# A change to a kernel

A Trainium2 kernel in raw Bass. Each change is traced through the code before it is run; then its result is given, and at the end why.

## The inputs

From the reference program:

~~~python
D_MODEL = 1024
BATCH = 1
SEQ = 512
DEPTH = 1
MEM_TOKENS = 256
D_FF = 2816
NORM_EPS = 1e-6
GDN_HEADS = 4
GDN_HEAD_DIM = 128
GDN_WIDTH = GDN_HEADS * GDN_HEAD_DIM
GDN_CONV = 4
GDN_CHUNK = 64
MOBA_HEADS = 4
MOBA_HEAD_DIM = 64
MOBA_WIDTH = MOBA_HEADS * MOBA_HEAD_DIM
MOBA_BLOCK = 256
MOBA_TOPK = 3
MOBA_Q_BLOCK = 128
MEM_HEADS = 4
MEM_HEAD_DIM = 64
MEM_WIDTH = MEM_HEADS * MEM_HEAD_DIM
D_MIX = GDN_WIDTH + MOBA_WIDTH + MEM_WIDTH
IN_SPLITS = (GDN_WIDTH, GDN_WIDTH, GDN_WIDTH, GDN_WIDTH, GDN_HEADS, GDN_HEADS,
             MOBA_WIDTH, MOBA_WIDTH, MOBA_WIDTH, MEM_WIDTH)
kernel_name = "hymba_gdn_moba_macaron_layer"
_drawn_inputs = setup_inputs
def setup_inputs(seed: int = 0) -> dict:
    key = jax.random.key(seed)
    ks = jax.random.split(key, 24)
    f32 = jnp.float32
    L = DEPTH
    d_in = sum(IN_SPLITS)
    def dense(k, fan_in, fan_out):
        return jax.random.normal(k, (L, fan_in, fan_out), f32) * fan_in ** -0.5
    def gain(k, n):
        return 1.0 + 0.02 * jax.random.normal(k, (L, n), f32)
    dt = jnp.exp(jax.random.uniform(ks[8], (L, GDN_HEADS), f32, math.log(1e-3), math.log(1e-1)))
    return {
        "x": jax.random.normal(ks[0], (BATCH, SEQ, D_MODEL), f32),
        "mem": jax.random.normal(ks[1], (BATCH, MEM_TOKENS, D_MODEL), f32),
        "ffn1_norm": gain(ks[2], D_MODEL),
        "ffn1_w_gate": dense(ks[3], D_MODEL, D_FF),
        "ffn1_w_up": dense(ks[4], D_MODEL, D_FF),
        "ffn1_w_down": dense(ks[5], D_FF, D_MODEL),
        "mix_norm": gain(ks[6], D_MODEL),
        "w_in": dense(ks[7], D_MODEL, d_in),
        "gdn_conv_w": jax.random.normal(ks[9], (L, GDN_CONV, 3 * GDN_WIDTH), f32) * GDN_CONV ** -0.5,
        "gdn_a_log": jnp.log(jax.random.uniform(ks[10], (L, GDN_HEADS), f32, 1.0, 16.0)),
        "gdn_dt_bias": dt + jnp.log(-jnp.expm1(-dt)),
        "gdn_out_norm": gain(ks[11], GDN_HEAD_DIM),
        "moba_q_norm": gain(ks[12], MOBA_HEAD_DIM),
        "moba_k_norm": gain(ks[13], MOBA_HEAD_DIM),
        "mem_norm": gain(ks[14], D_MODEL),
        "w_mem_kv": dense(ks[15], D_MODEL, 2 * MEM_WIDTH),
        "mem_q_norm": gain(ks[16], MEM_HEAD_DIM),
        "mem_k_norm": gain(ks[17], MEM_HEAD_DIM),
        "w_out": dense(ks[18], D_MIX, D_MODEL),
        "ffn2_norm": gain(ks[19], D_MODEL),
        "ffn2_w_gate": dense(ks[20], D_MODEL, D_FF),
        "ffn2_w_up": dense(ks[21], D_MODEL, D_FF),
        "ffn2_w_down": dense(ks[22], D_FF, D_MODEL),
    }
def setup_inputs(seed=0):
    import zlib
    import numpy as np
    out = dict(_drawn_inputs(seed))
    spreads = {}
    factors = {'ffn1_norm': 5.773,
     'mix_norm': 4.022,
     'gdn_out_norm': 20.352,
     'moba_q_norm': 196.241,
     'moba_k_norm': 144.86,
     'mem_norm': 32.981,
     'mem_q_norm': 27.458,
     'mem_k_norm': 33.616,
     'ffn2_norm': 34.517}
    for name, (base, spread) in spreads.items():
        noise = np.random.default_rng([zlib.crc32(name.encode()), seed]).standard_normal(out[name].shape)
        drawn = base * np.exp(spread * noise) if base else spread * noise
        out[name] = __import__('jax').numpy.asarray(drawn.astype(out[name].dtype))
    for name, factor in factors.items():
        out[name] = (out[name] * factor).astype(out[name].dtype)
    return out
~~~

## The kernel

This version passes the check below. Parts that the changes do not touch are left out, as marked.

~~~python
from contextlib import ExitStack
import concourse.bass as bass
from concourse import mybir
F32 = mybir.dt.float32
F32R = mybir.dt.float32r
ALU = mybir.AluOpType
ACT = mybir.ActivationFunctionType
AX = mybir.AxisListType
P = 128
T = 512
NC_ = T // P
D = 1024
KD = D // P
M = 256
MC = M // P
FG = 2816 // 256
# ... lines 17 to 28 left out
MV = 256 + 8
# ... lines 30 to 36 stand in the diff
HALF = T // 2
# ... lines 38 to 50 stand in the diff
C_REL = C_IDC + DH
# ... lines 52 to 62 left out
def build(nc, stream, fast_stream, x_in, mem_in, ab_in, small_in, const_in, out):
    with ExitStack() as ctx:
# ... lines 65 to 83 left out
        x, _, _ = place("x", [P, KD, T])
        ahi, a_hi0, _ = place("ahi", [P, KD, T], F32R)
        alo, a_lo0, _ = place("alo", [P, KD, T], F32R)
        raw, _, _ = place("raw", [P, RAW, 2048])
        whi, whi_at, _ = place("whi", [P, RING, 2048], F32R)
        wlo, wlo_at, _ = place("wlo", [P, RING, 2048], F32R)
        rbc, _, _ = place("rbc", [P, T])
        cst, _, _ = place("cst", [P, C_N])
        small, _, _ = place("small", [P, S_N])
        rtm, _, _ = place("rtm", [P, 3, NC_])
        rmem, _, _ = place("rmem", [P, 2, MC])
        msq_, _, _ = place("stat_mean", [P, 48])
        root, _, _ = place("stat_root", [P, 48])
        newt, _, _ = place("stat_newton", [P, 48])
        inv0, _, _ = place("stat_inv", [P, 48])
        rqk, _, _ = place("rqk", [P, 8, NC_])
        ratt, _, _ = place("ratt", [P, 6, NC_, 2])
        rmk, _, _ = place("rmk", [P, MC, H])
        gain_qk, _, _ = place("gain_qk", [P, 2])
        gates, _, _ = place("gates", [P, 16, 16])
        picks, _, _ = place("picks", [P, 4], F32R)
        columns_, columns_at, _ = place("columns", [P, P])
        column_parts, _, _ = place("column_parts", [P, 2, 16], F32R, at=columns_at)
        factor_parts, _, _ = place("factor_parts", [P, 2, 32], F32R, at=columns_at)
        rowmax, _, _ = place("rowmax", [P, 4])
        negmax, _, _ = place("negmax", [P, 4])
        rowsum, _, _ = place("rowsum", [P, 4])
        rowinv, _, _ = place("rowinv", [P, 4])
        cursor[0] = (cursor[0] + 255) // 256 * 256
        mid = cursor[0]
        qkv, _, _ = place("qkv", [P, 12, T])
        z, z_at, _ = place("z", [P, H, T])
        mq, _, _ = place("mq", [P, 2, T])
        mk, _, _ = place("mk", [P, 2, T])
        cq, cq_at, _ = place("cq", [P, 2, T])
        mv, _, _ = place("mv", [P, NC_, M])
        ck, _, _ = place("ck", [P, 2, M])
        cv, _, _ = place("cv", [P, MC, M])
        kt, kt_at, _ = place("kt", [P, NC_, H, P])
        pt, pt_at, _ = place("pt", [P, NC_, H, P])
        xt, xt_at, _ = place("xt", [P, NC_, H, P])
        dec, dec_at, _ = place("dec", [P, H, P])
        at_, at_at, _ = place("at", [P, 2, H, P])
        abr, _, _ = place("abr", [P, MV], at=dec_at)
        abhi, _, nxt = place("abhi", [P, MV], F32R, at=at_at)
        ablo, _, _ = place("ablo", [P, MV], F32R, at=nxt)
        _, spare, _ = place("spare", [P, T])
        top = cursor[0]
        assert top <= base + arena_bytes - 600, (top, base + arena_bytes)
        cin, _, nxt = place("cin", [P, 2, T + 4], at=kt_at)
        sqk, _, _ = place("sqk", [P, 4, T], at=xt_at)
        sqa, _, _ = place("sqa", [P, 4, T], at=z_at)
        blocks_, _, _ = place("blocks", [P, 2 * H, P], F32R, at=xt_at)
        blocks = blocks_[:, :, DH:P]
        pairs_pick, _, _ = place("pairs_pick", [P, 8, DH], F32R, at=z_at + 3 * T * 4)
        one = T * 4
        two = 2 * one
# ... lines 141 to 146 left out
        mem_ptr, _, _ = place("mem_ptr", [P, 2, MC, P], at=xt_at + two)
# ... lines 148 to 150 left out
        rsb, _, nxt = place("rsb", [P, H, P], at=a_lo0)
        vsb, _, nxt = place("vsb", [P, H, P], at=nxt)
        state, _, _ = place("state", [P, 2, H, P], at=nxt)
        gbuf, _, nxt = place("gbuf", [P, 2, T], at=mid)
        raw_gate, _, _ = place("raw_gate", [P, 2048], at=nxt)
        hhi, _, nxt = place("hhi", [P, 4, T], F32R, at=nxt)
        hlo, _, nxt2 = place("hlo", [P, 4, T], F32R, at=nxt)
        sqx, _, _ = place("sqx", [P, KD, T], at=z_at)
        memx, _, nxt = place("memx", [P, KD, M], at=kt_at)
        memhi, _, nxt = place("memhi", [P, KD, M], F32R, at=nxt)
        memlo, _, nxt = place("memlo", [P, KD, M], F32R, at=nxt)
        memsq, _, _ = place("memsq", [P, KD, M], at=cq_at)
        warm, _, _ = place("warm", [P, T], F32R, at=mid)
        msum, _, _ = place("msum", [P, M], at=at_at + 3 * M * 4)
        p6_at = nxt2
        mksq, _, nxt2 = place("mksq", [P, 2, M], at=nxt2)
        ck_rows, _, _ = place("ck_rows", [P, MC, M], at=spare)
        assert nxt2 <= z_at
        ahi2, _, _ = place("ahi2", [P, KD, T], F32R, at=kt_at)
        alo2, _, _ = place("alo2", [P, KD, T], F32R, at=z_at)
        sqx2, _, nxt2 = place("sqx2", [P, KD, T], at=mid + 2 * T * 4)
# ... lines 172 to 174 left out
        p6, _, nxt2 = place("p6", [P, 2, HALF], at=p6_at)
        u2, _, nxt2 = place("u2", [P, 2, HALF], at=nxt2)
        assert nxt2 <= z_at
        EIGHT = 2 * K2 * HALF * 4
# ... lines 179 to 183 left out
        raw_down = [place(f"raw_down{f}", [P, 2048], at=(kt_at + EIGHT, dec_at)[f])[0] for f in range(2)]
        sums = [[place(f"sums{f}_{g}", [P, 2048], at=(xt_at, xn_at[f])[g])[0] for g in range(2)] for f in range(2)]
        assert nxt <= top
        psum = [ctx.enter_context(nc.psum_tensor(f"bank{i}", [P, T], F32)) for i in range(8)]
# ... lines 188 to 211 left out
        def places(pos, n):
            while n:
                at = (PIECE // 128 + pos) % SLOTS
# ... lines 215 to 230 stand in the diff
            return {T_B11: x_block(f, 0, 0), T_1: tt[f][T_1][2][:], T_3: x_block(f, 0, 1), T_2: tt[f][T_2][2][:],
                    T_B21: x_block(f, 1, 0), T_4: tt[f][T_4][2][:], T_B22: x_block(f, 1, 1)}[j]
        def quarters(tiles, b, i):
            q = tiles[:, 2 * b:2 * b + 2, :].rearrange("p a (l t) -> p (a l) t", l=2)
            return q[:, 0::3, :] if i == 0 else q[:, 1:3, :]
        def two(i):
            return gbuf[:, i, :].rearrange("p (l t) -> p l t", l=2)
# ... lines 238 to 241 left out
        def gate(n, m=1):
# ... lines 243 to 257 left out
        w_hi, w_lo, w_used = sem("w_hi"), sem("w_lo"), sem("w_used")
        fast_in = [sem(f"fast_in{g}") for g in range(3)]
        xn_ready, t_sum, t_hi, t_lo, t2_lo = (sem(n) for n in ("xn_ready", "t_sum", "t_hi", "t_lo", "t2_lo"))
        s_ready, f_hi, f_lo, f_down_lo, f_used = (
            sem(n) for n in ("s_ready", "f_hi", "f_lo", "f_down_lo", "f_used"))
        four_done, p6_sb, c22_done, x_bank_done, y_bank_done, y_fixed = (
# ... lines 264 to 275 left out
        gate_done, gate_scaled, silu_done, up_done = (
            sem(n) for n in ("gate_done", "gate_scaled", "silu_done", "up_done"))
        silu_scaled, h_done, h_hi, h_lo = sem("silu_scaled"), sem("h_done"), sem("h_hi"), sem("h_lo")
# ... lines 279 to 337 left out
        def _(sp):
# ... lines 339 to 341 left out
            def unit(u):
# ... lines 343 to 354 left out
            sp.dma_start(cst[:, 0:C_LEV], const_in[:, 0:C_LEV]).then_inc(cst_in, 16)
            sp.dma_start(cst[:, C_SEL:C_N], const_in[:, C_SEL:C_N]).then_inc(cst_in, 16)
            sp.wait_ge(w_lo, 2)
            part(3, 0, 1024, half_in[1])
            part(3, 1024, 2048, raw_in[1])
            sp.wait_ge(w_hi, U_MEM + 1)
            unit(EARLY)
# ... lines 362 to 386 stand in the diff
                sp.wait_ge(w_lo, u + 1 - RAW)
                unit(u)
# ... lines 389 to 395 stand in the diff
            ffn_units(1)
            for d in range(KD - 1):
                sp.wait_ge(x_added, 2 * KD * FG - KD + d + 1)
                sp.dma_start(out[:, d, :], x[:, d, :]).then_inc(out_done, 16)
            d = KD - 1
            for c0, c1 in ((0, HALF), (HALF, T)):
                sp.wait_ge(x_added, 2 * KD * FG + (c0 > 0))
                sp.dma_start(out[:, d, c0:c1], x[:, d, c0:c1]).then_inc(out_done, 16)
            sp.wait_ge(out_done, 16 * (KD + 1))
        @block.gpsimd
        def _(pool):
            def split(u):
# ... lines 408 to 413 left out
                ins.then_inc(w_lo, 1)
            nc.gpsimd.memset(warm[:].bitcast(F32), 0.0).then_inc(warm_ready, 1)
            pool.wait_ge(w_lo, EARLY)
            def piece_low(f, i, q):
                g = (0, 0, 0, 0, 1, 1, 1, 1, 0, 0, 0, 1, 1, 1)[q]
# ... lines 419 to 431 stand in the diff
                            pool.wait_ge(t_hi, 7 * f + T_2 + 1)
                            pool.wait_ge(t_sum, 4 * f + 4)
# ... lines 434 to 441 stand in the diff
# ... lines 442 to 444 left out
            def masks(pair, l):
                if l == 0:
                    pool.wait_ge(at_ready, 4 * pair + 4)
                    if pair == 1:
                        pool.wait_ge(w_used, U_OUT)
# ... lines 450 to 481 left out
        def _(act):
            A = nc.scalar
            A.dma_start(small[:], small_in).then_inc(small_sem, 16)
# ... lines 485 to 491 stand in the diff
                    act.wait_ge(w_used, u + 1 - RING)
                A.activation(whi[:, u % RING, :], raw_unit(u), ACT.Copy).then_inc(w_hi, 1)
# ... lines 494 to 544 left out
            A.activation(abhi[:], abr[:], ACT.Copy).then_inc(ab_hi, 1)
# ... lines 546 to 548 left out
            for c in range(MC):
                A.activation(ck_rows[:, c, :], psum[4 + c][:, 0:M], ACT.Copy).then_inc(ck_raw, 1)
# ... lines 551 to 558 stand in the diff
                    act.wait_ge(h_done, 2 * FG * f + 2 * unit + a + 1)
                    if f == 0 and unit == 0 and a == 0:
                        act.wait_ge(w_lo, EARLY + 1)
                    A.activation(hhi[:, 2 * (unit % 2) + a, :], gbuf[:, a, :], ACT.Copy).then_inc(h_hi, 1)
            def t_high(f, j):
                if j == T_B11:
                    act.wait_ge(xn_ready, KD * f + K2)
                elif j in (T_1, T_3, T_2):
                    act.wait_ge(t_sum, 4 * f + j)
                elif j == T_4:
# ... lines 569 to 595 stand in the diff
                    act.wait_ge(f_used, USED * f + last - SLOTS + 2)
                whole = raw_of(f, g) if src == "raw" else sums[f][g][:]
                c0 = PIECE * at
                for ring_at, m in places(pos, n):
# ... lines 600 to 619 stand in the diff
                        pieces_high(f, i, 8, 2)
                        pieces_high(f, i, 10, 1)
# ... lines 622 to 630 stand in the diff
# ... lines 631 to 640 left out
                        if more:
                            pieces_high(f, i + 1, 1, 3)
                        fast_silu(f, i, 1)
                        if more:
# ... lines 645 to 655 stand in the diff
                        last_pieces(i, 1)
                        p6_copy(f, i, 1)
                        pieces_high(f, i + 1, 0, 1)
# ... lines 659 to 663 left out
            def ffn_start(f):
                v = U_SECOND[f]
                weight_hi(v + 1)
                silu_scaled_gate(f, 0)
                hidden_high(f, 0)
                weight_hi(v + 2)
                weight_hi(v + 3)
# ... lines 671 to 690 stand in the diff
# ... lines 691 to 695 left out
            def qk_row_copy(g):
                act.wait_ge(qk_rows, g + 1)
                A.activation(sqk[:, 0, :], psum[6][:], ACT.Copy).then_inc(qk_row_sb, 1)
# ... lines 699 to 958 left out
        def _(dve):
# ... lines 960 to 1076 left out
                                ALU.mult).then_inc(ck_ready, 1)
# ... lines 1078 to 1084 stand in the diff
                    product, r = psum[a], rbc
                    if n == 0:
                        dve.wait_ge(gate_out, a + 1)
# ... lines 1088 to 1098 stand in the diff
                    dve.wait_ge(silu_scaled, c + a + 1)
                    V.tensor_tensor(gbuf[:, a, :], psum[2 + a][:], gbuf[:, a, :], ALU.mult).then_inc(h_done, 1)
                if low:
                    hidden_low(f, unit)
            def hidden_low(f, unit):
                n, b = 2 * FG * f + 2 * unit, 2 * (unit % 2)
                for a in range(2):
                    dve.wait_ge(h_hi, n + a + 1)
                    V.tensor_tensor(hlo[:, b + a, :], gbuf[:, a, :], hhi[:, b + a, :].bitcast(F32),
                                    ALU.subtract).then_inc(h_lo, 1)
# ... lines 1109 to 1113 left out
            def t_total(f, j):
# ... lines 1115 to 1117 left out
                    a, b, n = x_block(f, 0, 0), x_block(f, 0, 1), n
# ... lines 1119 to 1125 stand in the diff
                if n:
                    dve.wait_ge(t_sum, n)
                V.tensor_tensor(t_source(f, j), a, b, ALU.subtract).then_inc(t_sum, 1)
            def t_low(f, j):
                dve.wait_ge(t_hi, 7 * f + j + 1)
                V.tensor_tensor(tt[f][j][1][:], t_source(f, j), tt[f][j][0][:].bitcast(F32),
# ... lines 1132 to 1140 stand in the diff
                link(V.tensor_tensor(s_[:, 0:2 * PIECE], r[:, PIECE:3 * PIECE], r[:, 2 * PIECE:4 * PIECE], ALU.add))
            def other_sums(f, i, g):
# ... lines 1143 to 1187 stand in the diff
                dve.wait_ge(down_done, before + (d + 1))
                V.scalar_tensor_tensor(out=x[:, d, :], in0=psum[4 + d % 4][:], scalar=0.5, in1=x[:, d, :],
                                       op0=ALU.mult, op1=ALU.add).then_inc(x_added, 1)
            def ffn(f):
                d0 = KD * FG * f
# ... lines 1193 to 1207 left out
                gate_scale(f, 1)
                t_total(f, T_1)
# ... lines 1210 to 1248 stand in the diff
                    if i == 0:
# ... lines 1250 to 1258 left out
                        ffn_add(before, 2)
                        ffn_add(before, 3)
                        weight_sums(f, 1, 1)
# ... lines 1262 to 1268 stand in the diff
                        fix(f, i, 0)
                        fix(f, i, 1)
                        ffn_add(before, 0)
# ... lines 1272 to 1725 left out
        def _(pe):
# ... lines 1727 to 1798 left out
            def down(u, b, free):
# ... lines 1800 to 1807 left out
            def fast_down(f, pos, b, free):
# ... lines 1809 to 1815 stand in the diff
                            out_bank = 4 + (d + 1) % 4
                            pe.wait_ge(x_added, free + d - 2)
                        for k in range(2):
                            (at, _), = places(pos + d // 4 * 2 + k, 1)
# ... lines 1820 to 1836 stand in the diff
                    for m, (a, b) in enumerate(((w[0], hi), (w[0], lo), (w[1], hi))):
                        ins = E.matmul(psum[bank][:, HALF * h:HALF * (h + 1)], a, b[:, k, :],
                                       start=start and k == 0 and m == 0, stop=k == K2 - 1 and m == 2,
                                       skip_group_check=True)
                        if k == 0 and m == 0:
                            ins.then_inc(f_used, 2 if fresh else 1)
                if done is not None:
# ... lines 1844 to 1857 stand in the diff
                pe.wait_ge(piece_hi, 1)
                pe.wait_ge(a_hi, 1)
                for (w, act_), (done, count) in zip(((whi, ahi), (wlo, ahi), (whi, alo)),
                                                    ((a_hi, 1), (piece_lo, 1), (a_lo, 1))):
                    pe.wait_ge(done, count)
# ... lines 1863 to 1879 left out
            def ffn(f, stage):
                n0, u0, d0 = 2 * FG * f, U_FFN[f], KD * FG * f
# ... lines 1882 to 1887 left out
                else:
# ... lines 1889 to 1896 left out
                    pe.wait_ge(w_lo, u0 + 2)
                    for k in range(KD):
                        if k == KD // 2:
                            x_sums(stage)
                        i = split_product(psum[2][:], wparts(u0 + 1, k, 0, P, 256),
                                          (x_hi[stage][:, k, :], x_lo[stage][:, k, :]), k, KD - 1,
# ... lines 1903 to 1910 stand in the diff
                            free = (silu_scaled, done - 1 + a)
                        elif f == 0:
# ... lines 1913 to 1916 left out
                    pe.wait_ge(w_lo, v + 2)
                    for a in range(2):
                        up_tile(v + 1, a, 2 + a, up_done, (h_done, n0 + 2 * n - 1 + a), a == 0, stage)
                    pe.wait_ge(w_lo, v + 3)
                    pe.wait_ge(h_lo, n0 + 2 * n)
                    pe.wait_ge(xn_ready, KD * (f + 1))
                    if f == 0 and n == 1:
                        pe.wait_ge(ck_raw, 2)
# ... lines 1925 to 1951 stand in the diff
                    pe.wait_ge(w_lo, U_IN + n + 1)
# ... lines 1953 to 2526 left out
def kernel(**inputs):
    import numpy as np
# ... lines 2529 to 2542 stand in the diff
                P, 2 * D)
# ... lines 2544 to 2550 stand in the diff
    starts = [2824, 2056, 2312, 1536, 1792]
# ... lines 2552 to 2565 stand in the diff
        [per_partition(a[n][0]) for n in ("ffn1_norm", "mix_norm", "ffn2_norm", "mem_norm")]
# ... lines 2567 to 2573 stand in the diff
# ... lines 2574 to 2586 left out
~~~

## The check

Each version is built for the chip and then run in the instruction-level simulator with its race detector on. The run must end, and the outputs must be finite and agree with the reference within bounds. A version can fail by a data race, a semaphore race, a deadlock, NaN or inf, wrong values, a read of memory that it has not written, or a refusal by the build. The simulator fills memory that was never written with NaN and refuses most reads of bytes that still belong to an earlier tile.

## Change 1, to the kernel above

~~~diff
--- before.py
+++ after.py
@@ -30,7 +30,6 @@
 U_OUT = U_IN + 12
 U_FFN = [0, U_OUT + 4]
 U_SECOND = [4, U_FFN[1] + 2]
-UNITS = U_SECOND[1] + 6
 RAW = 2
 RING = 3
 EARLY = 4
@@ -38,13 +37,15 @@
 K2 = KD // 2
 PIECE = 512
 SLOTS = RING * 4
-CLASSIC = 3
-FAST = FG - CLASSIC
+CLASSIC = (3, 2)
+FAST = tuple(FG - n for n in CLASSIC)
+UNITS = U_SECOND[1] + 3 * (CLASSIC[1] - 1)
 BODY = 18
 POOLED = 14
-USED = BODY * FAST + 3
-LAST_DOWN = BODY * FAST + 4
-LATE = (0, FAST - 1)
+USED = BODY * FAST[0] + 3
+LAST_DOWN = tuple(BODY * n + 4 for n in FAST)
+LATE = tuple((0, n - 1) for n in FAST)
+F0 = FAST[0]
 (T_B11, T_1, T_3, T_2, T_B21, T_B22, T_4) = range(7)
 C_ID, C_UP, C_ONE, C_NEG, C_LEV = 0, P, 2 * P, 3 * P, 4 * P
 C_IDC = C_LEV + (LEVELS - 1) * DH
@@ -215,16 +216,18 @@
                 m = min(n, SLOTS - at)
                 yield at * PIECE, m * PIECE
                 pos, n = pos + m, n - m
-        def down_at(i):
-            return BODY * i + (14 if i in LATE else 8)
-        def piece_at(i, q):
-            return BODY * i + (q if q < 8 or i in LATE else q + 4)
+        def down_at(f, i):
+            return BODY * i + (14 if i in LATE[f] else 8)
+        def piece_at(f, i, q):
+            return BODY * i + (q if q < 8 or i in LATE[f] else q + 4)
+        def before_last(f):
+            return U_SECOND[f] + 3 * (CLASSIC[f] - 2) + 1
         def in_ring(parts, at, n):
             return parts[:].rearrange("p s n -> p (s n)")[:, at:at + n]
         def raw_unit(u):
             return raw_gate[:] if u == EARLY else raw[:, u % RAW, :]
         def raw_of(f, g):
-            return raw_down[f][:] if g == 2 else raw[:, g, :]
+            return raw_down[f][:] if g == 2 else raw[:, (g + UNITS * f) % RAW, :]
         def x_block(f, j, l):
             return x_norm[f][:, K2 * j:K2 * (j + 1), HALF * l:HALF * (l + 1)]
         def t_source(f, j):
@@ -362,25 +365,25 @@
             sp.dma_start(abr[:], ab_in).then_inc(tables_in, 16)
             sp.dma_start(cst[:, C_LEV:C_SEL], const_in[:, C_LEV:C_SEL]).then_inc(tables_in, 16)
             def fast(f, i, g):
-                n = (3 * FAST + 1) * f + 3 * i + g
+                n = (3 * F0 + 1) * f + 3 * i + g
                 sp.dma_start(raw_of(f, g), fast_stream[n:n + 1, :, :].rearrange("o p n -> (o p) n")
                              ).then_inc(fast_in[g], 16)
             def ffn_units(f):
-                for i in range(FAST):
+                for i in range(FAST[f]):
                     for g in range(2):
                         if i == 0:
-                            sp.wait_ge(w_lo, U_SECOND[f] + 5 + g)
+                            sp.wait_ge(w_lo, before_last(f) + 1 + g)
                         else:
-                            sp.wait_ge(f_lo, POOLED * (FAST * f + i - 1) + (11, 14)[g])
+                            sp.wait_ge(f_lo, POOLED * (F0 * f + i - 1) + (11, 14)[g])
                         fast(f, i, g)
                     if i > 0:
-                        sp.wait_ge(f_down_lo, (FAST + 1) * f + i)
+                        sp.wait_ge(f_down_lo, (F0 + 1) * f + i)
                     elif f == 0:
                         sp.wait_ge(t_lo, 5)
                         sp.wait_ge(t_sum, 4)
                     fast(f, i, 2)
-                sp.wait_ge(f_down_lo, (FAST + 1) * f + FAST)
-                n = (3 * FAST + 1) * f + 3 * FAST
+                sp.wait_ge(f_down_lo, (F0 + 1) * f + FAST[f])
+                n = (3 * F0 + 1) * f + 3 * FAST[f]
                 sp.dma_start(raw_of(f, 2), fast_stream[n:n + 1, :, :].rearrange("o p n -> (o p) n")
                              ).then_inc(fast_in[2], 16)
             for u in range(EARLY + 1, U_IN):
@@ -389,7 +392,7 @@
             ffn_units(0)
             for u in range(U_IN, UNITS):
                 if u < U_IN + RAW:
-                    sp.wait_ge(f_lo, POOLED * (FAST - 1) + (11, 14)[u % RAW])
+                    sp.wait_ge(f_lo, POOLED * (F0 - 1) + (11, 14)[u % RAW])
                 else:
                     sp.wait_ge(w_lo, u + 1 - RAW)
                 unit(u)
@@ -419,13 +422,13 @@
                 src, at = (("raw", 3), ("sum", 0), ("sum", 1), ("sum", 2), ("raw", 3), ("sum", 0), ("sum", 1), ("sum", 2),
                            ("raw", 0), ("raw", 1), ("sum", 3), ("raw", 0), ("raw", 1), ("sum", 3))[q]
                 whole = raw_of(f, g) if src == "raw" else sums[f][g][:]
-                pos = piece_at(i, q)
-                pool.wait_ge(f_hi, (BODY * FAST + 4) * f + pos + 1)
+                pos = piece_at(f, i, q)
+                pool.wait_ge(f_hi, (BODY * F0 + 4) * f + pos + 1)
                 for ring_at, n in places(pos, 1):
                     nc.gpsimd.tensor_tensor(in_ring(wlo, ring_at, n), whole[:, PIECE * at:PIECE * (at + 1)],
                                             in_ring(whi, ring_at, n).bitcast(F32), ALU.subtract).then_inc(f_lo, 1)
             def ffn_low(f):
-                for i in range(FAST):
+                for i in range(FAST[f]):
                     for q in range(POOLED):
                         piece_low(f, i, q)
                         if i == 0 and q == 3:
@@ -434,8 +437,8 @@
                             nc.gpsimd.tensor_tensor(tt[f][T_2][1][:], t_source(f, T_2), tt[f][T_2][0][:].bitcast(F32),
                                                     ALU.subtract).then_inc(t2_lo, 1)
             def last_down_low(f):
-                pool.wait_ge(f_hi, (BODY * FAST + 4) * (f + 1))
-                (ring_at, n), = places(LAST_DOWN, 4)
+                pool.wait_ge(f_hi, (BODY * F0 + 4) * f + LAST_DOWN[f])
+                (ring_at, n), = places(LAST_DOWN[f], 4)
                 nc.gpsimd.tensor_tensor(in_ring(wlo, ring_at, n), raw_down[f][:], in_ring(whi, ring_at, n).bitcast(F32),
                                         ALU.subtract).then_inc(f_down_lo, 1)
             for u in range(EARLY, U_IN):
@@ -485,7 +488,7 @@
             def weight_hi(u):
                 act.wait_ge(raw_in[u % RAW], u // RAW * 16 + 16)
                 if u == U_IN:
-                    act.wait_ge(f_used, BODY * (FAST - 1) + 11)
+                    act.wait_ge(f_used, BODY * (F0 - 1) + 11)
                 elif u == U_IN + 1:
                     act.wait_ge(w_used, U_IN)
                 elif u >= RING:
@@ -551,8 +554,8 @@
                 A.activation(mksq[:, c, :], psum[4 + c][:, 0:M], ACT.Square).then_inc(ck_sq, 1)
             def silu_scaled_gate(f, unit):
                 for a in range(2):
-                    act.wait_ge(gate_scaled, 2 * CLASSIC * f + 2 * unit + a + 1)
-                    gate_silu = psum[a] if unit == 1 else gbuf[:, a, :]
+                    act.wait_ge(gate_scaled, 2 * CLASSIC[0] * f + 2 * unit + a + 1)
+                    gate_silu = psum[a] if 0 < unit < CLASSIC[f] - 1 else gbuf[:, a, :]
                     A.activation(gate_silu[:], gbuf[:, a, :], ACT.Silu).then_inc(silu_done, 1)
             def hidden_high(f, unit):
                 for a in range(2):
@@ -569,27 +572,27 @@
                     act.wait_ge(t_sum, 4 * f + 4)
                 else:
                     act.wait_ge(xn_ready, KD * f + KD)
-                    act.wait_ge(w_used, U_SECOND[f] + 5)
+                    act.wait_ge(w_used, before_last(f) + 1)
                 A.activation(tt[f][j][0][:], t_source(f, j), ACT.Copy).then_inc(t_hi, 1)
             def pieces_high(f, i, q, n):
-                pos = down_at(i) if q == 14 else piece_at(i, q)
-                if i == FAST:
-                    pos = LAST_DOWN
+                if i == FAST[f]:
+                    pos = LAST_DOWN[f]
                     g, src, at = 2, "raw", 0
-                    act.wait_ge(fast_in[2], 16 * ((FAST + 1) * f + FAST + 1))
+                    act.wait_ge(fast_in[2], 16 * ((F0 + 1) * f + FAST[f] + 1))
                 else:
+                    pos = down_at(f, i) if q == 14 else piece_at(f, i, q)
                     g = 2 if q >= 14 else 0 if q in (0, 1, 2, 3, 8, 9, 10) else 1
                     src, at = {0: ("raw", 3), 1: ("sum", 0), 4: ("raw", 3), 5: ("sum", 0), 8: ("raw", 0), 10: ("sum", 3),
                                11: ("raw", 0), 13: ("sum", 3), 14: ("raw", 0)}[q]
                     if src == "raw":
-                        act.wait_ge(fast_in[g], 16 * ((FAST + (g == 2)) * f + i + 1))
+                        act.wait_ge(fast_in[g], 16 * ((F0 + (g == 2)) * f + i + 1))
                     else:
-                        act.wait_ge(s_ready, 4 * (FAST * f + i) + 2 * g + (1 if at == 0 else 2))
+                        act.wait_ge(s_ready, 4 * (F0 * f + i) + 2 * g + (1 if at == 0 else 2))
                 last = pos + n - 1
                 if last < 4:
-                    act.wait_ge(w_used, U_SECOND[f] + 4)
+                    act.wait_ge(w_used, before_last(f))
                 elif last < 8:
-                    act.wait_ge(w_used, U_SECOND[f] + 5)
+                    act.wait_ge(w_used, before_last(f) + 1)
                 elif last < SLOTS:
                     act.wait_ge(f_used, USED * f + 1)
                 else:
@@ -600,20 +603,20 @@
                     A.activation(in_ring(whi, ring_at, m), whole[:, c0:c0 + m], ACT.Copy).then_inc(f_hi, m // PIECE)
                     c0 += m
             def p6_copy(f, i, g):
-                n = 2 * (FAST * f + i) + g
+                n = 2 * (F0 * f + i) + g
                 act.wait_ge(four_done, n + 1)
                 A.activation(p6[:, g, :], psum[2 * g][:, HALF:T], ACT.Copy).then_inc(p6_sb, 1)
             def fast_silu(f, i, e):
                 if e == 0:
-                    act.wait_ge(x_bank_done, 2 * (FAST * f + i) + 1)
-                    act.wait_ge(h_lo, 2 * FG * f + 2 * (i + CLASSIC))
+                    act.wait_ge(x_bank_done, 2 * (F0 * f + i) + 1)
+                    act.wait_ge(h_lo, 2 * FG * f + 2 * (i + CLASSIC[f]))
                 else:
-                    act.wait_ge(y_fixed, 2 * (FAST * f + i) + 1)
+                    act.wait_ge(y_fixed, 2 * (F0 * f + i) + 1)
                 A.activation(gbuf[:, e, :], psum[e][:], ACT.Silu).then_inc(silu_done, 1)
             def fast_hidden_high(f, i):
                 for e in range(2):
-                    act.wait_ge(h_done, 2 * FG * f + 2 * (i + CLASSIC) + e + 1)
-                    A.activation(quarters(hhi, (i + CLASSIC) % 2, e), two(e), ACT.Copy).then_inc(h_hi, 1)
+                    act.wait_ge(h_done, 2 * FG * f + 2 * (i + CLASSIC[f]) + e + 1)
+                    A.activation(quarters(hhi, (i + CLASSIC[f]) % 2, e), two(e), ACT.Copy).then_inc(h_hi, 1)
             def ffn_bodies(f):
                 def last_pieces(i, g):
                     if g == 0:
@@ -622,9 +625,9 @@
                     else:
                         pieces_high(f, i, 11, 2)
                         pieces_high(f, i, 13, 1)
-                for i in range(FAST):
-                    more = i < FAST - 1
-                    if i in LATE:
+                for i in range(FAST[f]):
+                    more = i < FAST[f] - 1
+                    if i in LATE[f]:
                         if i > 0:
                             fast_hidden_high(f, i - 1)
                         last_pieces(i, 0)
@@ -645,11 +648,11 @@
                             pieces_high(f, i + 1, 4, 1)
                             pieces_high(f, i + 1, 5, 3)
                         else:
-                            pieces_high(f, FAST, 0, 4)
+                            pieces_high(f, FAST[f], 0, 4)
                         fast_hidden_high(f, i)
                     else:
                         pieces_high(f, i, 14, 4)
-                        if i - 1 not in LATE:
+                        if i - 1 not in LATE[f]:
                             fast_hidden_high(f, i - 1)
                         last_pieces(i, 0)
                         p6_copy(f, i, 0)
@@ -671,20 +674,21 @@
                 t_high(f, T_B11)
                 t_high(f, T_1)
                 t_high(f, T_3)
-                silu_scaled_gate(f, 1)
-                weight_hi(v + 4)
-                hidden_high(f, 1)
-                weight_hi(v + 5)
+                if CLASSIC[f] > 2:
+                    silu_scaled_gate(f, 1)
+                    weight_hi(v + 4)
+                    hidden_high(f, 1)
+                    weight_hi(v + 5)
                 pieces_high(f, 0, 0, 1)
                 pieces_high(f, 0, 1, 3)
-                silu_scaled_gate(f, 2)
+                silu_scaled_gate(f, CLASSIC[f] - 1)
                 t_high(f, T_2)
                 pieces_high(f, 0, 4, 1)
                 t_high(f, T_B21)
                 t_high(f, T_B22)
                 t_high(f, T_4)
                 pieces_high(f, 0, 5, 3)
-                hidden_high(f, 2)
+                hidden_high(f, CLASSIC[f] - 1)
             ffn_start(0)
             ffn_bodies(0)
             weight_hi(U_IN)
@@ -1078,7 +1082,7 @@
             def gate_scale(f, unit):
                 n = 2 * FG * f + 2 * unit
                 for a in range(2):
-                    dve.wait_ge(gate_done, 2 * CLASSIC * f + 2 * unit + a + 1)
+                    dve.wait_ge(gate_done, 2 * CLASSIC[0] * f + 2 * unit + a + 1)
                     if n >= 2:
                         dve.wait_ge(h_hi, n + a - 1)
                         dve.wait_ge(h_lo, n + a - 1)
@@ -1088,11 +1092,11 @@
                         product, r = gbuf[:, a, :], psum[R_BANKS[0]]
                     V.tensor_tensor(gbuf[:, a, :], product[:], r[:], ALU.mult).then_inc(gate_scaled, 1)
             def hidden(f, unit, low=True):
-                n, c = 2 * FG * f + 2 * unit, 2 * CLASSIC * f + 2 * unit
+                n, c = 2 * FG * f + 2 * unit, 2 * CLASSIC[0] * f + 2 * unit
                 for a in range(2):
                     dve.wait_ge(silu_done, n + a + 1)
                     r = psum[R_BANKS[f]] if unit == 0 else rbc
-                    gate_silu = psum[a] if unit == 1 else gbuf[:, a, :]
+                    gate_silu = psum[a] if 0 < unit < CLASSIC[f] - 1 else gbuf[:, a, :]
                     V.tensor_tensor(gbuf[:, a, :], gate_silu[:], r[:], ALU.mult).then_inc(silu_scaled, 1)
                 for a in range(2):
                     dve.wait_ge(up_done, c + a + 1)
@@ -1119,7 +1123,7 @@
                 elif j == T_3:
                     a, b, n = x_block(f, 0, 1), x_block(f, 1, 1), n + 1
                 elif j == T_2:
-                    dve.wait_ge(w_used, U_SECOND[f] + 5)
+                    dve.wait_ge(w_used, before_last(f) + 1)
                     a, b, n = x_block(f, 0, 0), x_block(f, 0, 1), n + 2
                 else:
                     a, b, n = x_block(f, 1, 0), t_source(f, T_2), n + 3
@@ -1132,9 +1136,9 @@
                                 ALU.subtract).then_inc(t_lo, 1)
             def first_sums(f, i, g):
                 r, s_ = raw_of(f, g), sums[f][g]
-                dve.wait_ge(fast_in[g], 16 * (FAST * f + i + 1))
+                dve.wait_ge(fast_in[g], 16 * (F0 * f + i + 1))
                 if i > 0:
-                    dve.wait_ge(f_lo, POOLED * (FAST * f + i - 1) + (11, 14)[g])
+                    dve.wait_ge(f_lo, POOLED * (F0 * f + i - 1) + (11, 14)[g])
                 elif g == 1:
                     dve.wait_ge(t_lo, 6 * f + 3)
                     dve.wait_ge(t_sum, 4 * f + 3)
@@ -1143,45 +1147,45 @@
                 r, s_ = raw_of(f, g), sums[f][g]
                 V.tensor_tensor(s_[:, 2 * PIECE:3 * PIECE], s_[:, 0:PIECE], r[:, 3 * PIECE:4 * PIECE],
                                 ALU.add).then_inc(s_ready, 1)
-                dve.wait_ge(s_ready, 4 * (FAST * f + i) + 2 * g + 1)
+                dve.wait_ge(s_ready, 4 * (F0 * f + i) + 2 * g + 1)
                 V.tensor_tensor(s_[:, 3 * PIECE:4 * PIECE], s_[:, 2 * PIECE:3 * PIECE], r[:, 0:PIECE],
                                 ALU.add).then_inc(s_ready, 1)
             def weight_sums(f, i, g):
                 first_sums(f, i, g)
                 other_sums(f, i, g)
             def down_low(f, i):
-                dve.wait_ge(f_hi, (BODY * FAST + 4) * f + down_at(i) + 4)
+                dve.wait_ge(f_hi, (BODY * F0 + 4) * f + down_at(f, i) + 4)
                 c0 = 0
-                for ring_at, m in places(down_at(i), 4):
+                for ring_at, m in places(down_at(f, i), 4):
                     ins = V.tensor_tensor(in_ring(wlo, ring_at, m), raw_down[f][:, c0:c0 + m],
                                           in_ring(whi, ring_at, m).bitcast(F32), ALU.subtract)
                     c0 += m
                 ins.then_inc(f_down_lo, 1)
             def combine(f, i, g):
-                n = 2 * (FAST * f + i) + g
+                n = 2 * (F0 * f + i) + g
                 xb, yb = psum[2 * g], psum[2 * g + 1]
                 dve.wait_ge(p6_sb, n + 1)
                 link(V.tensor_tensor(u2[:, g, :], p6[:, g, :], xb[:, 0:HALF], ALU.subtract))
                 link(V.tensor_tensor(p6[:, g, :], u2[:, g, :], yb[:, 0:HALF], ALU.subtract))
                 V.tensor_tensor(xb[:, HALF:T], yb[:, HALF:T], p6[:, g, :], ALU.add).then_inc(c22_done, 1)
             def fix(f, i, g):
-                n = 2 * (FAST * f + i) + g
+                n = 2 * (F0 * f + i) + g
                 yb = psum[2 * g + 1]
                 dve.wait_ge(y_bank_done, n + 1)
                 V.tensor_tensor(yb[:, 0:HALF], yb[:, 0:HALF], u2[:, g, :], ALU.subtract)
                 V.tensor_tensor(yb[:, HALF:T], yb[:, HALF:T], u2[:, g, :], ALU.add).then_inc(y_fixed, 1)
             def fast_hidden(f, i):
                 for e in range(2):
-                    dve.wait_ge(silu_done, 2 * FG * f + 2 * (i + CLASSIC) + e + 1)
+                    dve.wait_ge(silu_done, 2 * FG * f + 2 * (i + CLASSIC[f]) + e + 1)
                     if e == 0:
-                        dve.wait_ge(x_bank_done, 2 * (FAST * f + i) + 2)
+                        dve.wait_ge(x_bank_done, 2 * (F0 * f + i) + 2)
                     else:
-                        dve.wait_ge(y_fixed, 2 * (FAST * f + i) + 2)
+                        dve.wait_ge(y_fixed, 2 * (F0 * f + i) + 2)
                     V.tensor_tensor(gbuf[:, e, :], psum[2 + e][:], gbuf[:, e, :], ALU.mult).then_inc(h_done, 1)
             def fast_hidden_low(f, i):
-                b = (i + CLASSIC) % 2
+                b = (i + CLASSIC[f]) % 2
                 for e in range(2):
-                    dve.wait_ge(h_hi, 2 * FG * f + 2 * (i + CLASSIC) + e + 1)
+                    dve.wait_ge(h_hi, 2 * FG * f + 2 * (i + CLASSIC[f]) + e + 1)
                     V.tensor_tensor(quarters(hlo, b, e), two(e), quarters(hhi, b, e).bitcast(F32),
                                     ALU.subtract).then_inc(h_lo, 1)
             def ffn_add(before, d):
@@ -1210,39 +1214,43 @@
                 t_total(f, T_3)
                 t_low(f, T_B11)
                 t_low(f, T_1)
-                for d in range(K2):
-                    ffn_add(d0, d)
-                hidden(f, 1, low=False)
-                for d in range(K2, KD):
-                    ffn_add(d0, d)
-                hidden_low(f, 1)
+                last = CLASSIC[f] - 1
+                if last > 1:
+                    for d in range(K2):
+                        ffn_add(d0, d)
+                    hidden(f, 1, low=False)
+                    for d in range(K2, KD):
+                        ffn_add(d0, d)
+                    hidden_low(f, 1)
                 t_low(f, T_3)
                 weight_sums(f, 0, 0)
-                gate_scale(f, 2)
+                if last > 1:
+                    gate_scale(f, last)
+                before = d0 + KD * (last - 1)
                 if f == 0:
                     dve.wait_ge(ab_hi, 1)
                     V.tensor_tensor(ablo[:], abr[:], abhi[:].bitcast(F32), ALU.subtract).then_inc(ab_lo, 1)
                 t_total(f, T_2)
                 t_total(f, T_4)
-                ffn_add(d0 + KD, 0)
-                ffn_add(d0 + KD, 1)
-                ffn_add(d0 + KD, 2)
+                ffn_add(before, 0)
+                ffn_add(before, 1)
+                ffn_add(before, 2)
                 first_sums(f, 0, 1)
-                ffn_add(d0 + KD, 3)
+                ffn_add(before, 3)
                 other_sums(f, 0, 1)
-                hidden(f, 2, low=False)
+                hidden(f, last, low=False)
                 t_low(f, T_B21)
-                ffn_add(d0 + KD, 4)
-                ffn_add(d0 + KD, 5)
+                ffn_add(before, 4)
+                ffn_add(before, 5)
                 t_low(f, T_B22)
-                ffn_add(d0 + KD, 6)
-                ffn_add(d0 + KD, 7)
+                ffn_add(before, 6)
+                ffn_add(before, 7)
                 combine(f, 0, 0)
                 t_low(f, T_4)
-                hidden_low(f, 2)
-                for i in range(FAST):
-                    before = d0 + KD * (i + CLASSIC - 1)
-                    if i > 0 and i - 1 not in LATE:
+                hidden_low(f, last)
+                for i in range(FAST[f]):
+                    before = d0 + KD * (i + CLASSIC[f] - 1)
+                    if i > 0 and i - 1 not in LATE[f]:
                         fix(f, i - 1, 1)
                         fast_hidden(f, i - 1)
                         fast_hidden_low(f, i - 1)
@@ -1262,7 +1270,7 @@
                         fast_hidden_low(f, 0)
                         for d in range(K2, KD):
                             ffn_add(before, d)
-                    elif i == FAST - 1:
+                    elif i == FAST[f] - 1:
                         combine(f, i, 0)
                         combine(f, i, 1)
                         down_low(f, i)
@@ -1809,7 +1817,7 @@
                 for d in range(KD):
                     if free + d - 3 > 0:
                         pe.wait_ge(x_added, free + d - 3)
-                    halves = f == 1 and pos == LAST_DOWN and d == KD - 1
+                    halves = f == 1 and pos == LAST_DOWN[f] and d == KD - 1
                     for c0, c1 in ((0, HALF), (HALF, T)) if halves else ((0, T),):
                         out_bank = 4 + d % 4
                         if c0:
@@ -1820,17 +1828,17 @@
                             at += d % 4 * P
                             i = split_product(psum[out_bank][:, c0:c1], (in_ring(whi, at, P), in_ring(wlo, at, P)),
                                               (hhi[:, 2 * b + k, c0:c1], hlo[:, 2 * b + k, c0:c1]), k, 1,
-                                              count=(f_used, 2 if pos == LAST_DOWN else 1) if d == 0 and k == 0
+                                              count=(f_used, 2 if pos == LAST_DOWN[f] else 1) if d == 0 and k == 0
                                               else (f_used, 2) if d == 4 and k == 0 else None)
                         i.then_inc(down_done, 1)
             def seventh(f, i, q, j, bank, h, start, fresh, done=None):
-                pe.wait_ge(f_lo, POOLED * (FAST * f + i) + q + 1)
+                pe.wait_ge(f_lo, POOLED * (F0 * f + i) + q + 1)
                 if i == 0:
                     if j == T_2:
                         pe.wait_ge(t2_lo, f + 1)
                     else:
                         pe.wait_ge(t_lo, 6 * f + (j if j > T_2 else j + 1))
-                (at, _), = places(piece_at(i, q), 1)
+                (at, _), = places(piece_at(f, i, q), 1)
                 hi, lo, _ = tt[f][j]
                 for k in range(K2):
                     w = tuple(in_ring(part, at + k * P, P) for part in (whi, wlo))
@@ -1844,14 +1852,14 @@
                     ins.then_inc(done, 1)
             def first_four(f, i, g):
                 q, xb, yb = 4 * g, 2 * g, 2 * g + 1
-                seventh(f, i, q, T_B11, xb, 0, True, g == 0 and i - 1 in LATE)
+                seventh(f, i, q, T_B11, xb, 0, True, g == 0 and i - 1 in LATE[f])
                 seventh(f, i, q + 1, T_1, yb, 0, True, False)
                 seventh(f, i, q + 2, T_3, yb, 1, False, False)
                 seventh(f, i, q + 3, T_2, xb, 1, False, False, four_done)
             def last_three(f, i, g):
                 q, xb, yb = 8 + 3 * g, 2 * g, 2 * g + 1
-                pe.wait_ge(c22_done, 2 * (FAST * f + i) + g + 1)
-                seventh(f, i, q, T_B21, xb, 0, False, g == 0 and i not in LATE, x_bank_done)
+                pe.wait_ge(c22_done, 2 * (F0 * f + i) + g + 1)
+                seventh(f, i, q, T_B21, xb, 0, False, g == 0 and i not in LATE[f], x_bank_done)
                 seventh(f, i, q + 1, T_4, yb, 1, False, False)
                 seventh(f, i, q + 2, T_B22, yb, 0, False, False, y_bank_done)
             def first_pair():
@@ -1903,8 +1911,8 @@
                                           used=k == 0)
                     i.then_inc(up_done, 1)
                     up_tile(u0 + 1, 1, 3, up_done, stage=stage)
-                for n in range(1, CLASSIC):
-                    v, done = U_SECOND[f] + 3 * (n - 1), 2 * CLASSIC * f + 2 * n
+                for n in range(1, CLASSIC[f]):
+                    v, done = U_SECOND[f] + 3 * (n - 1), 2 * CLASSIC[0] * f + 2 * n
                     pe.wait_ge(w_lo, v + 1)
                     for a in range(2):
                         if n == 2:
@@ -1925,27 +1933,27 @@
                         pe.wait_ge(ck_sq, 2)
                         pe.wait_ge(cv_raw, MC)
                     down(v + 2, (n - 1) % 2, d0 + KD * (n - 1))
-                for i in range(FAST):
-                    h = n0 + 2 * (i + CLASSIC)
+                for i in range(FAST[f]):
+                    h = n0 + 2 * (i + CLASSIC[f])
                     if i == 0:
-                        pe.wait_ge(gate_scaled, 2 * CLASSIC * (f + 1))
+                        pe.wait_ge(gate_scaled, 2 * CLASSIC[0] * f + 2 * CLASSIC[f])
                     else:
                         pe.wait_ge(silu_done, h)
                     first_four(f, i, 0)
                     pe.wait_ge(h_done, h)
                     first_four(f, i, 1)
-                    if i in LATE:
+                    if i in LATE[f]:
                         last_three(f, i, 0)
                         last_three(f, i, 1)
-                    pe.wait_ge(f_down_lo, (FAST + 1) * f + i + 1)
+                    pe.wait_ge(f_down_lo, (F0 + 1) * f + i + 1)
                     pe.wait_ge(h_lo, h)
-                    fast_down(f, down_at(i), (i + CLASSIC - 1) % 2, d0 + KD * (i + CLASSIC - 1))
-                    if i not in LATE:
+                    fast_down(f, down_at(f, i), (i + CLASSIC[f] - 1) % 2, d0 + KD * (i + CLASSIC[f] - 1))
+                    if i not in LATE[f]:
                         last_three(f, i, 0)
                         last_three(f, i, 1)
-                pe.wait_ge(f_down_lo, (FAST + 1) * (f + 1))
+                pe.wait_ge(f_down_lo, (F0 + 1) * f + FAST[f] + 1)
                 pe.wait_ge(h_lo, n0 + 2 * FG)
-                fast_down(f, LAST_DOWN, (FG - 1) % 2, d0 + KD * (FG - 1))
+                fast_down(f, LAST_DOWN[f], (FG - 1) % 2, d0 + KD * (FG - 1))
             ffn(0, 0)
             def in_part(q, n, a, k0, k1):
                 if k0 == 0 and n >= 6:
@@ -2529,14 +2537,14 @@
     import concourse.bacc as bacc
     from concourse.bass_utils import run_bass_kernel_spmd
     a = {k: np.ascontiguousarray(v) for k, v in inputs.items()}
-    def ffn_units(g, u, d):
+    def ffn_units(n, g, u, d):
         def down(i):
             return d[256 * i:256 * (i + 1)].reshape(2, P, D).transpose(1, 0, 2).reshape(P, 2 * D)
         units = [columns(w, 0, 256) for w in (g, u)]
-        for i in range(1, CLASSIC):
+        for i in range(1, n):
             units += [columns(g, 256 * i, 256), columns(u, 256 * i, 256), down(i - 1)]
         return units
-    def fast_units(g, u, d):
+    def fast_units(n, g, u, d):
         def blocks(w, i):
             b = w[:, 256 * i:256 * (i + 1)].reshape(2, K2, P, 2, P)
             return np.stack([b[1, :, :, 0], b[1, :, :, 1], b[0, :, :, 1], b[0, :, :, 0]]).transpose(2, 0, 1, 3).reshape(
@@ -2544,7 +2552,7 @@
         def down(i):
             return d[256 * i:256 * (i + 1)].reshape(2, P, 2, 512).transpose(1, 2, 0, 3).reshape(P, 2 * D)
         units = []
-        for i in range(CLASSIC, FG):
+        for i in range(n, FG):
             units += [blocks(g, i), blocks(u, i), down(i - 1)]
         return units + [down(FG - 1)]
     w_in, w_out, w_kv = a["w_in"][0], a["w_out"][0], a["w_mem_kv"][0]
@@ -2552,14 +2560,14 @@
     mv_ab = np.concatenate([w_in[:, 2568:2824], w_in[:, 2048:2056]], axis=1).reshape(KD, P, MV)
     mv_unit = np.zeros((P, 2048), np.float32)
     mv_unit[:, :(KD - 1) * MV] = mv_ab[:KD - 1].transpose(1, 0, 2).reshape(P, (KD - 1) * MV)
-    first = ffn_units(a["ffn1_w_gate"][0], a["ffn1_w_up"][0], a["ffn1_w_down"][0])
+    first = ffn_units(CLASSIC[0], a["ffn1_w_gate"][0], a["ffn1_w_up"][0], a["ffn1_w_down"][0])
     both = np.stack([w.reshape(P, KD, 256) for w in first[:2]], axis=2).reshape(P, 2, 2048)
     units = [both[:, 0], both[:, 1]] + [w_kv[DH * 8 * i:DH * 8 * (i + 1)].reshape(4, P, 2 * M).transpose(1, 0, 2).reshape(P, 8 * M)
                          for i in range(2)] + first[2:]
     units += [columns(w_in, 256 * i, 256) for i in range(6)] + [mv_unit]
     units += [columns(w_in, s, 256) for s in starts]
     units += [columns(w_out, 256 * i, 256) for i in range(4)]
-    units += ffn_units(a["ffn2_w_gate"][0], a["ffn2_w_up"][0], a["ffn2_w_down"][0])
+    units += ffn_units(CLASSIC[1], a["ffn2_w_gate"][0], a["ffn2_w_up"][0], a["ffn2_w_down"][0])
     def per_partition(v):
         return v.reshape(-1, P).T
     small = np.concatenate(
@@ -2567,7 +2575,8 @@
         + [a["gdn_conv_w"][0].reshape(4, 12, P).transpose(2, 1, 0).reshape(P, 48), a["gdn_out_norm"][0][:, None]]
         + [np.concatenate([a[n][0]] * 2)[:, None] for n in ("moba_q_norm", "moba_k_norm", "mem_q_norm", "mem_k_norm")]
         + [np.broadcast_to(a[n], (P, H)) for n in ("gdn_a_log", "gdn_dt_bias")], axis=1)
-    fast = [x for n in ("ffn1", "ffn2") for x in fast_units(*(a[f"{n}_w_{k}"][0] for k in ("gate", "up", "down")))]
+    fast = [x for f, n in enumerate(("ffn1", "ffn2"))
+            for x in fast_units(CLASSIC[f], *(a[f"{n}_w_{k}"][0] for k in ("gate", "up", "down")))]
     arrays = {
         "stream": np.stack(units),
         "fast_in": np.stack(fast),
~~~

### Trace

1. Hunks in order.
 - Constants: CLASSIC=(3,2), FAST=(8,9), F0=8, UNITS=U_SECOND[1]+3, USED=147, LAST_DOWN=(148,166), LATE=((0,7),(0,8)).
 - Helpers: `down_at`, `piece_at` gain f; `before_last` is new; `raw_of` picks raw slot `(g + UNITS * f) % RAW`.
 - SP: `fast`, `ffn_units` counts on w_lo, f_lo, f_down_lo; the unit loop `range(U_IN, UNITS)` shrinks.
 - Pool: `piece_low`, `ffn_low`, `last_down_low` waits on f_hi.
 - ACT: `weight_hi(U_IN)` wait, `silu_scaled_gate` (psum or gbuf), `t_high`, `pieces_high`, `p6_copy`, `fast_silu`, `fast_hidden_high`, `ffn_bodies`; `ffn_start` puts v+4 and v+5 under `CLASSIC[f] > 2`.
 - DVE: `gate_scale`, `hidden`, `t_total`, sums, `down_low`, `combine`, `fix`, `fast_hidden`, and the prologue of `ffn`.
 - PE: `fast_down`, `seventh`, `first_four`, `last_three`, the classic and fast loops of `ffn`.
 - Host: `ffn_units(n, ...)`, `fast_units(n, ...)`, number of units in `stream`.

2. Unit numbering. For f=1 the host emits gate 0, up 0, then for i=1 only: gate 1, up 1, down 0. With v=U_SECOND[1], those last three are v, v+1, v+2. UNITS=v+3, so v+2 is the last valid unit. U_IN sits in left-out lines; U_SECOND[0]=4 plus six units suggests 10, hence U_SECOND[1]=28 and UNITS=31. The old value was 34, with v+5=33 last.

3. Ring alignment at the start of f=1. Unit 30 is in ring slot 30%3=0, and `places` starts at (4+0)%12=4, which is slot 1. Positions 0..3 replace unit 28 and wait for `w_used` of before_last(1)=29; positions 4..7 replace unit 29 and wait for 30; positions 8..11 replace unit 30 and wait for f_used 147+1. The three waits match the three occupants.

4. Raw slots. Unit 29 is in raw[1] and unit 30 in raw[0]. `raw_of(1,0)` is raw[(0+31)%2]=raw[1], loaded after w_lo 30; `raw_of(1,1)` is raw[0], loaded after w_lo 31. Both are the units that free those buffers, so the UNITS term does its job.

5. f_used total of FFN 0. Body 7's down at 140 gives 141 at d=0 and 143 at d=4; the last down adds 2 and 2, giving 147=USED. `weight_hi(U_IN)` waits for 18*7+11=137, so pieces up to 135 are done; those at 132..135 held ring positions 4..7. The count agrees.

6. Does LAST_DOWN[1]=166 land badly? (4+166)%12=2, so it takes slots 2..5 in one run, and the single-element unpack in `last_down_low` holds. The previous users are pieces 154..157. `pieces_high` waits for local 169-12+2=159, which is raised by the first matmul of the down at 158, after all of `last_three`. Other downs sit at (18i+12)%12, 0 or 6, or at 6 for i=0 and i=8; none wraps. `last_down_low` waits for 148+166=314, exactly 148 plus 18*9+4. No fault here.

7. FFN 0 trips. With f=0, before_last=4+3+1=8, before_last+1=9=U_SECOND+5, and F0=8 equals the old FAST. All its counts are as they were; `0 < unit < 2` selects unit 1 as before.

8. gate_scaled base. 2*CLASSIC[0]*1=6; f=1 adds units 0 and 1, reaching 10. PE waits for 6+4=10 before the first body. `hidden` uses c=6 for up_done, and f=0 produced six. These hold. In `ffn` on DVE, `gate_scale(f, 1)` is kept unconditional and last=1 skips the second one, so unit 1 is scaled once. The adds start at before=d0+0, once each for unit 0.

9. ACT program for f=1. The printed, unchanged lines of `ffn_start` are `weight_hi(v + 1)`, `silu_scaled_gate(f, 0)`, `hidden_high(f, 0)`, `weight_hi(v + 2)`, `weight_hi(v + 3)`, and the hunk begins right after them at `t_high(f, T_B11)`. Only v+4 and v+5 became conditional. Question: does unit v+3 exist for f=1? By step 2 it equals UNITS=31, one past the last. For f=0 it is 7, a real unit.

10. What does `weight_hi(31)` wait for? `act.wait_ge(raw_in[u % RAW], u // RAW * 16 + 16)` is raw_in[1] >= 15*16+16=256. The increments on raw_in[1] come from odd units, one 16 each: 1, 3, ..., 29 are fifteen units, 240. The body of `unit` is left out, yet the same formula for unit 29 asks for 240, so unit 29 completes that count. `for u in range(U_IN, UNITS)` stops at 30, and the fast loads of FFN 1 raise `fast_in[g]`, never raw_in. Parity of the unseen U_IN does not matter: the wait at u=UNITS always needs one more unit of its parity than SP sends.

11. Can anything else release it? `part(3, ...)` raises half_in[1] and raw_in[1] for unit 3, already within the count. SP after the loop runs `ffn_units(1)` and the output stores, neither on raw_in. So ACT stands at `weight_hi(v + 3)` for ever. Behind it in ACT's stream are `t_high(1, T_B11)`, the pieces, and `silu_scaled_gate(1, 1)`.

12. Consequence for the others. Pool waits for f_hi above 148, PE lacks f_lo of body 0 and h_done of unit 1, DVE in `hidden(f, 1, low=False)` lacks silu_done, and SP waits for x_added that never comes. Nothing reaches the output stores. The call of `ffn_start(1)` is in left-out lines; the per-f arguments and U_SECOND[1] make f=1 its other use.

13. Could another fault come first? FFN 0 is unaltered in count, and the middle section depends on UNITS through the SP loop, whose units up to 30 are loaded as before. ACT's f=1 accesses before the stop are the classic ones, with unchanged waits. The forecast is a stop: a wait for a weight unit that is never sent, certain on every schedule. The slot and count changes elsewhere appear consistent.

Verdict before the run: it deadlocks (chance of passing: 3 in 100).

### Result

The version deadlocked.

~~~text
DeadlockException: Deadlock detected!
simulate(): machine quiescent with 50 timeline(s) still parked — deadlock:
  core 0 I-1945: parked on SemWait { wait: SyncWait { sync_type: semaphore, id: 123, ant_name: Some("raw_in1"), wait_mode: sem_ge_imm, wait_value: Some(256), wait_reg: None }, receive_overhead_ns: 4 }
  core 0 I-330: parked on SemWait { wait: SyncWait { sync_type: semaphore, id: 137, ant_name: Some("f_lo"), wait_mode: sem_ge_imm, wait_value: Some(123), wait_reg: None }, receive_overhead_ns: 0 }
  core 0 I-3940: parked on SemWait { wait: SyncWait { sync_type: semaphore, id: 132, ant_name: Some("t_hi"), wait_mode: sem_ge_imm, wait_value: Some(8), wait_reg: None }, receive_overhead_ns: 7 }
  core 0 I-726: parked on SemWait { wait: SyncWait { sync_type: semaphore, id: 136, ant_name: Some("f_hi"), wait_mode: sem_ge_imm, wait_value: Some(149), wait_reg: None }, receive_overhead_ns: 35 }
[cut]
~~~

## Trying a fix

Steps 9 and 10 found it: `raw_in1` parked at 256 is `weight_hi(31)`, left unguarded when v+4 and v+5 were guarded. Downstream, `f_hi` 149 is Pool's, `t_hi` 8 is `t_low(1, T_B11)`, and `f_lo` 123 is SP's reload. The message is cut after these.

~~~diff
--- before.py
+++ after.py
@@ -671,5 +671,6 @@
                 hidden_high(f, 0)
                 weight_hi(v + 2)
-                weight_hi(v + 3)
+                if CLASSIC[f] > 2:
+                    weight_hi(v + 3)
                 t_high(f, T_B11)
                 t_high(f, T_1)
~~~

ACT now prepares units 28 to 30 for FFN 1 and goes straight on to `t_high`, while FFN 0 keeps unit 7. Ring positions 4 to 11 then wait for `w_used` 29, `w_used` 30 and `f_used` 148, which match their occupants. The risk is a fault hidden behind the stop, in the nine bodies of FFN 1 or in left-out aliases and loops; the printed counts agree, so a pass is likely. Chance of passing: 86 in 100.

The patched version passed the check.

The pass confirms that the surplus wait was the only fault the check meets; it was not run on a chip. The guard cures it: no order is added, and nothing of the change is given up. No other place needs mending in the printed lines. The forecast's "units 28 to 30" rests partly on a left-out line: the printed calls in `ffn_start` for FFN 1 prepare 29 and 30. Its "Ring positions 4 to 11" is wrong: the three waits belong to the stream positions 0 to 11, which `places` puts at ring positions 4 to 7 (`w_used` 29), 8 to 11 (`w_used` 30) and 0 to 3 (`f_used` 148).

## Why change 1 failed

A consumer may ask only for units that the producer sends. The code gives the rule: SP's `range(U_IN, UNITS)` and the host's `range(1, n)` follow CLASSIC[1], and `weight_hi` has to follow it too. Before the change both FFNs had three classic units and UNITS was 34, so unit 31 was sent. The skill's page on debugging hangs lists unsatisfiable semaphore waits as a cause, so a chip would hang too (not run).

The trace in hindsight. The verdict before the run was right, by the true cause; steps 9 and 10 decided it. Step 12 is false in two places. "DVE in `hidden(f, 1, low=False)` lacks silu_done": DVE meets `t_low(f, T_B11)` earlier, and the message shows that wait; for f = 1 the `hidden` of unit 1 is the later line `hidden(f, last, low=False)`, with last = 1, which DVE never reaches. "SP waits for x_added that never comes": SP stops earlier, in `ffn_units(1)`, on `f_lo`, with 14 * 8 = 112 reached. The step's PE clause ("PE lacks f_lo of body 0 and h_done of unit 1") likely names too late a stop as well: DVE is parked before its first printed `ffn_add` of FFN 1, so PE probably waits for `x_added` inside `down(v + 2, ...)`, before body 0. The body of `down` is left out and PE's line of the message is cut, so this is inferred. The value 256 confirms unit 31, and with it the guess U_SECOND[1] = 28. The patched version's pass agrees with the ring and count checks of steps 3 to 8 in the simulator.

To carry over. When a per-phase count shortens a stream of loads, list every consumer call by index, including those just outside the new guard, and compare the highest index asked for with the last one the producer sends.
